# A change to a kernel

A Trainium2 kernel in raw Bass. Each change is traced through the code before it is run; then its result is given, and at the end why.

## The inputs

From the reference program:

~~~python
D_MODEL = 1024
BATCH = 1
SEQ = 256
DEPTH = 2
D_MIX = D_MODEL
DIFF_WIDTH = D_MIX // 2
DSA_WIDTH = D_MIX - DIFF_WIDTH
DIFF_HEADS = 4
DIFF_V_DIM = DIFF_WIDTH // DIFF_HEADS
DIFF_QK_DIM = DIFF_V_DIM // 2
DSA_HEADS = 4
DSA_HEAD_DIM = DSA_WIDTH // DSA_HEADS
IDX_HEADS = 8
IDX_DIM = 64
INDEX_TOPK = 256
ROPE_THETA = 500000.0
ROPE_FRACTION = 4
Q_BLOCK = 128
NORM_EPS = 1e-6
SUBLN_EPS = 1e-5
LN_EPS = 1e-6
SPLIT_SIZES = (
    DIFF_WIDTH, DIFF_WIDTH, DIFF_WIDTH, DIFF_WIDTH,
    DSA_WIDTH, DSA_WIDTH, DSA_WIDTH, DSA_WIDTH,
    IDX_HEADS * IDX_DIM, IDX_DIM, IDX_HEADS,
)
N_IN = sum(SPLIT_SIZES)
SPLIT_OFFSETS = [int(o) for o in np.cumsum(SPLIT_SIZES)[:-1]]
kernel_name = 'hybrid_diffattn_dsa_parallel_heads'
_drawn_inputs = setup_inputs
def setup_inputs(seed: int = 0) -> dict:
    key = jax.random.key(seed)
    ks = jax.random.split(key, 14)
    nrm = jax.random.normal
    f32 = jnp.float32
    return {
        'x': nrm(ks[0], (BATCH, SEQ, D_MODEL), f32),
        'positions': jnp.arange(SEQ, dtype=jnp.int32),
        'pre_norm_w': 1.0 + 0.02 * nrm(ks[1], (DEPTH, D_MODEL), f32),
        'post_norm_w': 1.0 + 0.02 * nrm(ks[2], (DEPTH, D_MODEL), f32),
        'w_in': nrm(ks[3], (DEPTH, D_MODEL, N_IN), f32) * D_MODEL ** -0.5,
        'w_out': nrm(ks[4], (DEPTH, D_MIX, D_MODEL), f32) * D_MIX ** -0.5,
        'lambda_q1': 0.1 * nrm(ks[5], (DEPTH, DIFF_QK_DIM), f32),
        'lambda_k1': 0.1 * nrm(ks[6], (DEPTH, DIFF_QK_DIM), f32),
        'lambda_q2': 0.1 * nrm(ks[7], (DEPTH, DIFF_QK_DIM), f32),
        'lambda_k2': 0.1 * nrm(ks[8], (DEPTH, DIFF_QK_DIM), f32),
        'diff_subln_w': 1.0 + 0.02 * nrm(ks[9], (DEPTH, DIFF_V_DIM), f32),
        'idx_k_norm_w': 1.0 + 0.02 * nrm(ks[10], (DEPTH, IDX_DIM), f32),
        'idx_k_norm_b': 0.02 * nrm(ks[11], (DEPTH, IDX_DIM), f32),
    }
def setup_inputs(seed=0):
    import zlib
    import numpy as np
    out = dict(_drawn_inputs(seed))
    spreads = {}
    factors = {}
    for name, (base, spread) in spreads.items():
        noise = np.random.default_rng([zlib.crc32(name.encode()), seed]).standard_normal(out[name].shape)
        drawn = base * np.exp(spread * noise) if base else spread * noise
        out[name] = __import__('jax').numpy.asarray(drawn.astype(out[name].dtype))
    for name, factor in factors.items():
        out[name] = (out[name] * factor).astype(out[name].dtype)
    return out
~~~

## The kernel

This version passes the check below. Parts that the changes do not touch are left out, as marked.

~~~python
from contextlib import ExitStack
import numpy as np
import concourse.bass as bass
from concourse import mybir
F32 = mybir.dt.float32
F32R = mybir.dt.float32r
I32 = mybir.dt.int32
ALU = mybir.AluOpType
ACT = mybir.ActivationFunctionType
AX = mybir.AxisListType
P = 128
DEPTH = 2
SEQ = 256
D_MODEL = 1024
WIDTH = 512
HEADS = 4
E = WIDTH // HEADS
DIFF_QK = E // 2
IDX_HEADS = 8
IDX_DIM = WIDTH // IDX_HEADS
N_IN = 9 * WIDTH + IDX_DIM + IDX_HEADS
TOPK = min(256, SEQ // 4)
ROPE_THETA = 500000.0
ROPE_FRACTION = 4
NORM_EPS, SUBLN_EPS, LN_EPS = 1e-6, 1e-5, 1e-6
BLOCKS = SEQ // P
# ... lines 27 to 29 left out
SPLIT = WIDTH // 2
CUTS = (slice(0, WIDTH), slice(WIDTH, D_MODEL))
LAST_CUTS = (slice(0, WIDTH), slice(WIDTH, WIDTH + SPLIT), slice(WIDTH + SPLIT, D_MODEL))
WARM_UP = 7
HALF = KT // 2
FREQ_AT = DEPTH * KT + DEPTH + BLOCKS
# ... lines 36 to 48 stand in the diff
RING = 4
assert UNITS % RING == 0
REST = [(c, b) for c in range(2, CHUNKS) for b in range(BLOCKS)]
def order(layer):
    return ([(0, 0), (0, 1), (1, 0), (1, 1)] if layer == 0 else [(0, 0), (1, 0), (0, 1), (1, 1)]) + REST
def place(layer, chunk, b):
    return order(layer).index((chunk, b))
HD = DIFF_QK // ROPE_FRACTION // 2
HS = E // ROPE_FRACTION // 2
NF = HD + HS
PRE_N = FREQ_AT + NF
XT_N = PRE_N + KT * SEQ
ROW = dict(lq1=DIFF_QK, lk1=DIFF_QK, lq2=DIFF_QK, lk2=DIFF_QK, ik_w=IDX_DIM, ik_b=IDX_DIM,
           post=D_MODEL, lam_init=1, one_minus=1)
AT = {}
# ... lines 64 to 72 stand in the diff
S_USES = 15
SCORES_IN_O = (2, 3, 8, 9)
SCORES_IN_S = tuple(j for j in range(S_USES) if j not in SCORES_IN_O)
class Count:
    def __init__(self, sem, per_layer, before=0):
        self.sem, self.per_layer, self.before = sem, per_layer, before
    def at(self, layer, n):
        return layer * self.per_layer + (self.before + n)
def build_trunk(nc, x, x_t, rows, w_in, w_out, scratch, out):
    ctx = ExitStack()
    with ctx:
# ... lines 84 to 89 left out
        def count(name, per_layer, before=0):
            return Count(sem(name), per_layer, before)
# ... lines 92 to 100 left out
        nat = sb("nat", [P, 2, BLOCKS, WIDTH])
# ... lines 102 to 104 left out
        ik2 = sb("ik2", [P, BLOCKS, 2, IDX_DIM])
        iqT = sb("iqT", [P, BLOCKS, HEADS, P])
        ikT = sb("ikT", [P, SEQ])
        dqT = sb("dqT", [P, BLOCKS, HEADS, P])
        dkT = sb("dkT", [P, HEADS, SEQ])
        sqT = sb("sqT", [P, BLOCKS, HEADS, P])
# ... lines 111 to 113 left out
        pT = sb("pT", [P, 3, WIDTH])
# ... lines 115 to 123 left out
        causal = sb("causal", [P, SEQ])
# ... lines 125 to 141 left out
        S = [pb("bank_s0", [P, WIDTH]), pb("bank_s1", [P, WIDTH])]
# ... lines 143 to 159 left out
        proj_done = count("proj_done", GROUPS)
        proj_moved = count("proj_moved", GROUPS)
# ... lines 162 to 170 left out
        t_filled = count("t_filled", T_USES, -T_IK)
        t_drained = count("t_drained", T_USES, -T_IK)
# ... lines 173 to 186 left out
        ik_ready = count("ik_ready", 1)
        h_hi_done = count("h_hi_done", 4, -4)
        h_lo_done = count("h_lo_done", 4, -4)
# ... lines 190 to 199 stand in the diff
        mixn_ready = count("mixn_ready", 4, 2)
        lam_summed = count("lam_summed", 1)
# ... lines 202 to 208 left out
        pool_chain = count("pool_chain", POOL_STEPS)
# ... lines 210 to 213 left out
        def chunk_width(u):
            return WIDTHS[u // 2] if u < IN_UNITS else WIDTH
# ... lines 216 to 249 left out
        def _(sp):
            cuts = [0, x_at(1)] + [x_at(FIRST_TILES * q) for q in range(1, 4)] + [XT_N]
            def put(n, written):
                for i in range(SQUARES):
                    to = scratch[n].rearrange("(j r) a (i c) -> i r a j c", j=SQUARES, i=SQUARES)[i]
                    sp.dma_start(to, squares[i * LANES:(i + 1) * LANES, :].rearrange("r (a j c) -> r a j c", j=SQUARES, c=LANES)).then_inc(written, 16)
            def get(n, dst, landed):
                sp.dma_start(dst[:, :, :, :].rearrange("p b f t -> p (b f) t"), scratch[n]).then_inc(landed, 16)
            def turned(i):
                sp.dma_start(xt[:, cuts[i]:cuts[i + 1]], x_t[:, cuts[i]:cuts[i + 1]]).then_inc(xt_landed[i], 16)
            def first_tile(k, landed):
                sp.dma_start(tile(raw, k), weights(0, 0)[:, k:k + 1, :]).then_inc(landed, 16)
            turned(0)
            turned(1)
            first_tile(1, tile_landed[1])
            turned(2)
            first_tile(2, tile_landed[2])
            first_tile(3, raw_landed[0].sem)
            turned(3)
            sp.dma_start(piece(raw, 1, 0), weights(0, 1)[:, 0:FIRST_TILES, :]).then_inc(piece_landed, 16)
            turned(4)
            sp.dma_start(piece(raw, 1, 1), weights(0, 1)[:, FIRST_TILES:HALF, :]).then_inc(raw_landed[1].sem, 16)
            for u in range(2, RING):
                sp.dma_start(unit(raw, u), weights(0, u)).then_inc(raw_landed[u].sem, 16)
            for b in range(BLOCKS):
# ... lines 275 to 298 stand in the diff
                        sp.dma_start(prm[:, :], rows[0:1, :].to_broadcast([P, ROW_N])).then_inc(prm_landed.sem, 16)
                if layer < DEPTH - 1:
                    for u in range(RING):
                        sp.wait_ge(lo_done.sem, lo_done.at(layer, UNITS - RING + u + 1))
                        sp.dma_start(unit(raw, u), weights(layer + 1, u)).then_inc(raw_landed[u].sem, 16)
                    sp.wait_ge(y_read.sem, y_read.at(layer, 2))
                    sp.dma_start(prm[:, :], rows[layer + 1:layer + 2, :].to_broadcast([P, ROW_N])).then_inc(prm_landed.sem, 16)
            for b in range(BLOCKS):
                cuts = LAST_CUTS if b == 1 else CUTS
                for n, part in enumerate(cuts):
                    sp.wait_ge(x_ready.sem, x_ready.at(DEPTH, 2 * b + n + 1))
                    sp.dma_start(out[0, b * P:(b + 1) * P, part], xres[:, b, part]).then_inc(out_landed, 16)
            sp.wait_ge(out_landed, 16 * (len(CUTS) + len(LAST_CUTS)))
        @block.tensor
        def _(pe):
            def turn_x(layer, b):
                for n in range(2):
                    pe.wait_ge(x_ready.sem, x_ready.at(layer, 2 * b + n + 1))
                    pe.wait_ge(t_drained.sem, t_drained.at(layer, 2 * b + n - 1))
# ... lines 318 to 321 left out
            def body(layer):
                def bank_t(j):
                    if layer or j >= T_IK + 2:
                        pe.wait_ge(t_drained.sem, t_drained.at(layer, j - 1))
# ... lines 326 to 335 left out
                def turn(j, parts):
                    bank = bank_t(j)
                    for n, part in enumerate(parts):
                        mm = pe.transpose(bank[:, n * P:(n + 1) * P], part, ident[:, :])
                    mm.then_inc(t_filled.sem, 1)
                def turn_nat(j, slot, rope):
                    pe.wait_ge(rope_done.sem, rope_done.at(layer, rope))
                    for n in range(2):
                        turn(j + n, [nat[:, slot, b, f * P:(f + 1) * P] for f in (2 * n, 2 * n + 1) for b in range(BLOCKS)])
                def part_of(g, half):
                    chunk, b = order(layer)[g]
# ... lines 347 to 349 left out
                    if layer:
                        pe.wait_ge(h_hi_done.sem, h_hi_done.at(layer, 2 * b + half + 1))
# ... lines 352 to 354 left out
                    if layer:
                        pe.wait_ge(h_lo_done.sem, h_lo_done.at(layer, 2 * b + half + 1))
# ... lines 357 to 419 left out
                def first(g):
                    if layer == 0 and g < 6:
                        pass
                    elif layer == 0 and g < 8:
                        pe.wait_ge(proj_moved.sem, proj_moved.at(layer, g - 5))
                    elif g < 2:
                        pe.wait_ge(y_read.sem, y_read.at(layer, -1))
                    else:
                        pe.wait_ge(proj_moved.sem, proj_moved.at(layer, g - 1))
                    mm = part_of(g, 0)
                    if order(layer)[g][1] == 1:
                        mm.then_inc(first_half_used.sem, 1)
                def second(g):
                    part_of(g, 1).then_inc(proj_done.sem, 1)
# ... lines 434 to 460 left out
                def values(o, b, v, tiles, drained, moved):
                    pe.wait_ge(t_drained.sem, t_drained.at(layer, drained))
                    pe.wait_ge(proj_moved.sem, proj_moved.at(layer, moved))
# ... lines 464 to 474 left out
                def out_part(half, b, n):
# ... lines 476 to 479 left out
                    for j, bank in enumerate(ends if split else Y[b][n:n + 1]):
# ... lines 481 to 487 left out
                        if split and half == 1 and j == 0:
# ... lines 489 to 492 left out
                else:
                    first(0)
                    second(0)
                    first(1)
                    turn_x(layer, 1)
                    second(1)
                for g in range(2, 7):
                    first(g)
                    second(g)
                if layer == 0:
                    pe.wait_ge(proj_moved.sem, proj_moved.at(layer, 4))
                    pe.wait_ge(rope_done.sem, rope_done.at(layer, 1))
                    for n in range(2):
                        for i in range(4):
# ... lines 507 to 538 stand in the diff
                first(14)
                second(14)
                first(15)
                pe.wait_ge(combined.sem, combined.at(layer, 1))
                turn_probs(T_PD0, 6, 0, HEADS)
                diff_scores(10, 1, (2, 3))
                second(15)
                pe.wait_ge(combined.sem, combined.at(layer, 2))
                turn_probs(T_PD1A, 8, 1, 2)
                first(16)
                second(16)
                turn_nat(T_SK, 0, 5)
                first(17)
# ... lines 552 to 558 stand in the diff
                first(18)
                dsa_scores(13, 1, (0, 1))
                dsa_scores(14, 1, (2, 3))
                values(1, 1, v_diff, [[slot(1 + h // 2, 2 * (h % 2) + t) for t in range(2)] for h in range(HEADS)],
                       T_PD1B + 1, place(layer, DV, 1) + 1)
                second(18)
                turn_mix(T_MD0, 0, 0)
                first(19)
                pe.wait_ge(exps_done.sem, exps_done.at(layer, 13 - S_DIFF0))
                turn_probs(T_PS0, 12, 0, HEADS)
                second(19)
                turn_mix(T_MD1, 1, 1)
                values(2, 0, v_dsa, [[slot(0, h)] for h in range(HEADS)], T_PS0 + 1, place(layer, SV, 0) + 1)
                pe.wait_ge(exps_done.sem, exps_done.at(layer, 15 - S_DIFF0))
                turn_probs(T_PS1A, 13, 1, 2)
                pe.wait_ge(t_drained.sem, t_drained.at(layer, T_MD0 + 1))
                out_part(0, 0, 0)
                turn_probs(T_PS1B, 14, 1, 2)
                turn_mix(T_MS0, 0, 2)
                pe.wait_ge(proj_moved.sem, proj_moved.at(layer, GROUPS))
# ... lines 579 to 581 left out
                pe.wait_ge(t_drained.sem, t_drained.at(layer, T_MS0 + 1))
                out_part(1, 0, 0)
                out_part(1, 0, 1).then_inc(y_done.sem, 1)
                pe.wait_ge(t_drained.sem, t_drained.at(layer, T_MD1 + 1))
# ... lines 586 to 588 left out
                pe.wait_ge(t_drained.sem, t_drained.at(layer, T_MS1 + 1))
# ... lines 590 to 600 left out
        def _(act):
            def split_hi(layer, u):
                if u >= RING:
                    v = u - RING
                    if v % 2 == 0:
                        act.wait_ge(first_half_used.sem, first_half_used.at(layer, v // 2 + 1))
                    else:
                        act.wait_ge(proj_done.sem, proj_done.at(layer, place(layer, v // 2, 1) + 1))
                act.wait_ge(raw_landed[u % RING].sem, raw_landed[u % RING].at(layer, 16 * (u // RING + 1)))
                act.activation(unit(w_hi, u), unit(raw, u), ACT.Copy).then_inc(hi_done.sem, 1)
            def x_hi(layer, b):
                for n in range(2):
                    j = 2 * b + n
                    act.wait_ge(t_drained.sem, t_drained.at(layer, j + 1))
                    act.activation(h_hi[:, HALF * n:HALF * (n + 1), b * P:(b + 1) * P],
                                   pT[:, j % 3, :].rearrange("p (k t) -> p k t", k=HALF), ACT.Copy).then_inc(h_hi_done.sem, 1)
# ... lines 617 to 623 left out
            def turned(k):
# ... lines 625 to 628 left out
            def body(layer):
                def move(g):
                    chunk, b = order(layer)[g]
                    bank = bank_of(layer, g)
                    act.wait_ge(proj_done.sem, proj_done.at(layer, g + 1))
                    if chunk == MIXED:
                        act.activation(ikn[:, b, :], bank[:, 0:TAIL_N], ACT.Copy, scale=rx[:, b:b + 1])
                        act.activation(gate[:, b, 0, 0:CUT - TAIL_N], bank[:, TAIL_N:CUT], ACT.Silu,
                                       scale=rx[:, b:b + 1]).then_inc(proj_moved.sem, 1)
                        return
                    dst = {DG: gate[:, b, 0, CUT - TAIL_N:WIDTH], SG: gate[:, b, 1, :], DV: v_diff[:, b, :],
                           SV: v_dsa[:, b, :], IQ: nat[:, 0, b, :], DQ: nat[:, 1, b, :], DK: nat[:, 0, b, :],
                           SQ: nat[:, 1, b, :], SK: nat[:, 0, b, :]}[chunk]
                    if g == place(layer, 0, b):
# ... lines 643 to 652 stand in the diff
                def relu(j):
                    act.wait_ge(s_filled.sem, s_filled.at(layer, j + 1))
                    if j >= 4:
                        act.wait_ge(idx_used.sem, idx_used.at(layer, j - 3))
                    act.activation(pbuf[:, j % 4, :], score_bank(j)[:, :], ACT.Relu).then_inc(s_freed.sem, 1)
# ... lines 658 to 665 left out
                def square_o(b):
                    act.wait_ge(o_filled.sem, o_filled.at(layer, b + 1))
                    for h in range(HEADS):
                        ins = act.activation(mixn[:, b, h * E:(h + 1) * E], O[b][:, h * E:(h + 1) * E], ACT.Square,
                                             accum_out=ms_o[:, HEADS * b + h:HEADS * b + h + 1])
# ... lines 671 to 688 left out
                split_hi(layer, 3)
# ... lines 690 to 692 left out
                if layer == 0:
                    split_hi(layer, 4)
                    split_hi(layer, 5)
                move(0)
                if layer:
                    x_hi(layer, 1)
                move(1)
                if layer:
                    split_hi(layer, 4)
                move(2)
                if layer:
                    split_hi(layer, 5)
                    split_hi(layer, 6)
                move(3)
# ... lines 707 to 723 stand in the diff
                split_hi(layer, 14)
                move(11)
                act.wait_ge(lam_summed.sem, lam_summed.at(layer, 1))
                act.activation(lam_e, lam_s, ACT.Exp).then_inc(lam_exped.sem, 1)
# ... lines 728 to 744 stand in the diff
                exps(12, 0, 4)
                move(17)
                square_o(0)
                split_hi(layer, 21)
# ... lines 749 to 751 left out
                move(18)
                split_hi(layer, 22)
                move(19)
                split_hi(layer, 23)
                square_y(0, 0)
                square_y(0, 1)
                if layer < DEPTH - 1:
                    act.wait_ge(out_unit_used.sem, out_unit_used.at(layer, 1))
                    split_hi(layer + 1, 0)
                    act.wait_ge(out_unit_used.sem, out_unit_used.at(layer, 2))
                    split_hi(layer + 1, 1)
# ... lines 763 to 770 left out
            for c in range(2):
                act.dma_start(corner(raw, c), w_in[0, 0:P, c * SPLIT:(c + 1) * SPLIT]).then_inc(corner_landed[c], 16)
# ... lines 773 to 800 left out
        def _(dve):
            steps = [0]
            def split_lo(layer, u):
                dve.wait_ge(hi_done.sem, hi_done.at(layer, u + 1))
                dve.tensor_tensor(unit(w_lo, u), unit(raw, u), unit(w_hi, u).bitcast(F32), ALU.subtract).then_inc(lo_done.sem, 1)
            def drain_x(layer, b):
                for n in range(2):
# ... lines 808 to 812 left out
                    dve.tensor_tensor(pT[:, j % 3, :].rearrange("p (k t) -> p k t", k=HALF),
                                      T[j % 2][:, :].rearrange("p (k t) -> p k t", k=HALF), w, ALU.mult).then_inc(t_drained.sem, 1)
# ... lines 815 to 820 left out
            def body(layer):
# ... lines 822 to 830 left out
                def drain(j, dst, scale=None):
                    dve.wait_ge(t_filled.sem, t_filled.at(layer, j + 1))
                    if scale is None:
                        ins = dve.tensor_copy(dst, T[j % 2][:, 0:dst.free_size()])
                    else:
                        ins = dve.tensor_scalar(dst, T[j % 2][:, :], scale, None, ALU.mult)
                    ins.then_inc(t_drained.sem, 1)
                def drain_pair(j, dst, scale=None):
                    for n in range(2):
                        drain(j + n, dst[:, 2 * n:2 * n + 2, :].rearrange("p f t -> p (f t)"), scale)
                def turn_squares(slot, rope, done):
                    dve.wait_ge(rope_done.sem, rope_done.at(layer, rope))
                    dve.transpose(squares, nat[:, slot, :, :].rearrange("p b n -> p (b n)")).then_inc(done, 1)
                def drain_mix(j, dst_hi, dst_lo, b, weight=None):
# ... lines 845 to 850 left out
                    else:
                        link(dve.tensor_scalar(dst_hi[part], src, weight, None, ALU.mult))
# ... lines 853 to 859 stand in the diff
                    mark(dve.tensor_scalar(iw.rearrange("p (b h) -> p b h", b=BLOCKS), ikn[:, :, IDX_DIM:IDX_DIM + IDX_HEADS],
                                           IDX_HEADS ** -0.5 * IDX_DIM ** -0.5, None, ALU.mult))
                    settle()
                    for b in range(BLOCKS):
                        ins = dve.bn_aggr(ik_mv[:, 2 * b:2 * b + 2], ik_st[:, 6 * b:6 * b + 6])
# ... lines 865 to 870 stand in the diff
                        mark(dve.tensor_scalar(ik2[:, b, 0, :], ikn[:, b, 0:IDX_DIM], ik_mv[:, 2 * b:2 * b + 1],
                                               ik_r[:, b:b + 1], ALU.subtract, ALU.mult))
                    settle()
                    wide = [P, BLOCKS, IDX_DIM]
                    link(dve.tensor_tensor(k, k, param("ik_w")[:, None, :].to_broadcast(wide), ALU.mult))
                    link(dve.tensor_tensor(k, k, param("ik_b")[:, None, :].to_broadcast(wide), ALU.add))
                    cos = tab[:, 0, :].rearrange("p (b h d) -> p b h d", b=BLOCKS, d=2 * HD)[:, :, 0, :]
                    sin = tab[:, 1, :].rearrange("p (b h d) -> p b h d", b=BLOCKS, d=2 * HD)[:, :, 0, :]
                    c = ik_tmp[:, 0]
                    s = ik_tmp[:, 1]
                    mark(dve.tensor_tensor(c, k[:, :, 0:2 * HD], cos, ALU.mult))
                    mark(dve.tensor_tensor(s[:, :, 0:HD], k[:, :, HD:2 * HD], sin[:, :, 0:HD], ALU.mult))
                    mark(dve.tensor_tensor(s[:, :, HD:2 * HD], k[:, :, 0:HD], sin[:, :, HD:2 * HD], ALU.mult))
                    settle()
                    link(dve.tensor_tensor(k[:, :, 0:2 * HD], c, s, ALU.add))
                    dve.tensor_copy(ik2[:, :, 1, :], k).then_inc(ik_ready.sem, 1)
                def index_sum(j, b, heads):
                    dve.wait_ge(s_freed.sem, s_freed.at(layer, j + 1))
                    n = P * (b + 1)
                    for i, h in enumerate(heads):
                        first = causal[:, P:SEQ] if b == 0 else causal[:, :]
# ... lines 892 to 898 left out
                def choose(b, rounds):
                    for _ in range(rounds):
                        link(dve.max(top8[:, :], work[b][:, :]))
                        link(dve.match_replace(work[b][:, :], top8[:, :], work[b][:, :], TAKEN))
                def mask_unchosen(b):
                    link(dve.tensor_scalar(work[b][:, :], work[b][:, :], TAKEN_ABOVE, NEG, ALU.is_gt, ALU.mult))
                    if b == 0:
                        link(dve.tensor_tensor(work[b][:, :], work[b][:, :], causal[:, P:SEQ], ALU.min))
                def mask_scores(j, b, n_rows, mask):
                    dve.wait_ge(s_filled.sem, s_filled.at(layer, j + 1))
                    if j in (10, 11):
                        dve.wait_ge(t_filled.sem, t_filled.at(layer, T_PD0 + 1))
                    n, r = P * (b + 1), 4 * (j % 4)
                    for i in range(n_rows):
                        ins = dve.tensor_tensor_reduce(pbuf[:, j % 4, i * n:(i + 1) * n], score_bank(j)[:, i * n:(i + 1) * n], mask,
                                                       -1.0, -TAKEN, ALU.add, ALU.min, neg_max[:, r + i:r + i + 1])
                    ins.then_inc(s_freed.sem, 1)
                def combine(j, b, n_heads, kept_at):
                    n, r = P * (b + 1), 4 * (j % 4)
                    dve.wait_ge(exps_done.sem, exps_done.at(layer, j + 2 - S_DIFF0))
                    first, second = sums[:, r:r + n_heads], sums[:, r + 4:r + 4 + n_heads]
                    ratio, kept = inv[:, r + 4:r + 4 + n_heads], sum_sq[:, HEADS * b + kept_at:HEADS * b + kept_at + n_heads]
                    mark(dve.scalar_tensor_tensor(out=kept, in0=first, scalar=E * SUBLN_EPS, in1=first, op0=ALU.mult, op1=ALU.mult))
                    link(dve.reciprocal(ratio, second))
                    link(dve.scalar_tensor_tensor(out=ratio, in0=ratio, scalar=neg_lam, in1=first, op0=ALU.mult, op1=ALU.mult))
                    for i in range(n_heads):
                        p0 = pbuf[:, j % 4, i * n:(i + 1) * n]
                        p1 = pbuf[:, j % 4 + 1, i * n:(i + 1) * n]
                        ins = dve.scalar_tensor_tensor(out=p0, in0=p1, scalar=inv[:, r + 4 + i:r + 5 + i], in1=p0, op0=ALU.mult, op1=ALU.add)
                        if i < n_heads - 1:
                            mark(ins)
                    ins.then_inc(combined.sem, 1)
# ... lines 931 to 947 left out
                def weight_y(b):
# ... lines 949 to 951 left out
                    weigh(Y[b][0], slice(0, WIDTH))
                    if layer == DEPTH - 1 and b == 1:
                        dve.wait_ge(y_squared.sem, y_squared.at(layer, 4))
                        weigh(ends[0], slice(WIDTH, WIDTH + SPLIT))
                        dve.wait_ge(y_squared.sem, y_squared.at(layer, 5))
                        ins = weigh(ends[1], slice(WIDTH + SPLIT, D_MODEL))
                    else:
                        dve.wait_ge(y_squared.sem, y_squared.at(layer, 2 * b + 2))
                        ins = weigh(Y[b][1], slice(WIDTH, D_MODEL))
# ... lines 961 to 967 left out
                split_lo(layer, 3)
                if layer:
# ... lines 970 to 1039 stand in the diff
                split_lo(layer, 20)
                gate_diff(0)
                split_lo(layer, 21)
                mask_scores(13, 1, 2, work[1][:, :])
                mask_scores(14, 1, 2, work[1][:, :])
                dve.wait_ge(subln_ready.sem, subln_ready.at(layer, 1))
                drain_mix(T_MD0, m_hi, m_lo, 0, subln)
                gate_diff(1)
                drain(T_PS0, pT[:, 0, :])
                split_lo(layer, 22)
                drain_mix(T_MD1, m_hi, m_lo, 1, subln)
                drain(T_PS1A, pT[:, 1, :])
                gate_dsa(0)
                drain(T_PS1B, pT[:, 2, :])
                drain_mix(T_MS0, h_hi, h_lo, 0)
                split_lo(layer, 23)
# ... lines 1056 to 1058 left out
                drain_mix(T_MS1, h_hi, h_lo, 1)
# ... lines 1060 to 1097 left out
            split_lo(0, 2)
# ... lines 1099 to 1101 left out
        def _(pool):
# ... lines 1103 to 1110 left out
                pool.tensor_scalar(rd[:, b:b + 1], rx[:, b:b + 1], DIFF_QK ** -0.5, None, ALU.mult)
                pool.tensor_scalar(rs[:, b:b + 1], rx[:, b:b + 1], E ** -0.5, None, ALU.mult).then_inc(rq_ready.sem, 1)
            def settle_setup(ins):
# ... lines 1114 to 1122 stand in the diff
                    for part in range(2):
                        to = slice(part * half, (part + 1) * half)
                        settle_setup(pool.tensor_copy(c[:, :, :, to], cos))
                        settle_setup(pool.tensor_scalar(s[:, :, :, to], sin, (-1.0, 1.0)[part], None, ALU.mult))
            def rotary_angles():
# ... lines 1128 to 1134 left out
                settle_setup(pool.tensor_scalar(whole, ang, 1.0 / (2.0 * np.pi), magic, ALU.mult, ALU.add))
# ... lines 1136 to 1140 left out
                settle_setup(pool.tensor_scalar(arg[:, 1, :], ang, 0.5 * np.pi, None, ALU.add))
# ... lines 1142 to 1144 left out
            def body(layer):
# ... lines 1146 to 1153 left out
                def rope(chunk, heads, half, table):
                    pool.wait_ge(proj_moved.sem, proj_moved.at(layer, place(layer, chunk, 1) + 1))
                    order = (IQ, DQ, DK, SQ, SK).index(chunk)
# ... lines 1157 to 1159 left out
                    v = nat[:, slot, :, :].rearrange("p b (h d) -> p (b h) d", h=heads)
                    cos, sin, c, s = (a.rearrange("p (g d) -> p g d", d=2 * half)
                                      for a in (tab[:, table, :], tab[:, table + 1, :], rt[:, 0, :], rt[:, 1, :]))
                    link(pool.tensor_tensor(c, v[:, :, 0:2 * half], cos, ALU.mult))
                    link(pool.tensor_tensor(s[:, :, 0:half], v[:, :, half:2 * half], sin[:, :, 0:half], ALU.mult))
                    link(pool.tensor_tensor(s[:, :, half:2 * half], v[:, :, 0:half], sin[:, :, half:2 * half], ALU.mult))
# ... lines 1166 to 1173 stand in the diff
                pool.wait_ge(ik_var.sem, ik_var.at(layer, 1))
                link(pool.tensor_scalar(ik_e, ik_mv[:, 1:4:2], LN_EPS, None, ALU.add))
# ... lines 1176 to 1181 stand in the diff
                    pool.wait_ge(o_squared.sem, o_squared.at(layer, b + 1))
                    part = slice(HEADS * b, HEADS * (b + 1))
# ... lines 1184 to 1203 left out
            pool.memset(neg_half, -0.5).then_inc(neg_half_ready, 1)
            settle_setup(pool.memset(causal[:, :], 0.0))
# ... lines 1206 to 1211 stand in the diff
                body(layer)
DVE_STEPS = 81
POOL_STEPS = 22
def kernel(x, positions, pre_norm_w, post_norm_w, w_in, w_out, lambda_q1, lambda_k1, lambda_q2, lambda_k2,
# ... lines 1216 to 1219 left out
    freqs = np.concatenate([np.float32(ROPE_THETA) ** (-np.arange(0, 2 * n, 2, dtype=np.float32) / np.float32(2 * n))
                            for n in (HD, HS)]).astype(np.float32)[None, :]
    init = [0.8 - 0.6 * math.exp(-0.3 * layer) for layer in range(DEPTH)]
    consts = np.array([[v, 1.0 - v] for v in init], np.float32)
# ... lines 1224 to 1230 stand in the diff
        "rows": f(np.concatenate([np.asarray(a) for a in (lambda_q1, lambda_k1, lambda_q2, lambda_k2,
                                                          idx_k_norm_w, idx_k_norm_b, post_norm_w)] + [consts], axis=1)),
        "w_in": f(w_cols), "w_out": f(w_out),
    }
# ... lines 1235 to 1241 stand in the diff
~~~

## The check

Each version is built for the chip and then run in the instruction-level simulator with its race detector on. The run must end, and the outputs must be finite and agree with the reference within bounds. A version can fail by a data race, a semaphore race, a deadlock, NaN or inf, wrong values, a read of memory that it has not written, or a refusal by the build. The simulator fills memory that was never written with NaN and refuses most reads of bytes that still belong to an earlier tile.

## Change 1, to the kernel above

~~~diff
--- before.py
+++ after.py
@@ -36,13 +36,15 @@
 NEG = -1e30
 TAKEN = -3e38
 TAKEN_ABOVE = -2e38
-IQ, MIXED, DG, SG, DQ, DK, SQ, SK, DV, SV = range(10)
-PARTS = (8, 9, 3, 7, 0, 1, 4, 5, 2, 6)
+IQ, MIXED, DQ, DK, DG, SG, SQ, SK, DV, SV = range(10)
 TAIL_N = IDX_DIM + IDX_HEADS
 CUT = (TAIL_N + WIDTH) // 2
 WIDTHS = [CUT if c in (MIXED, DG) else WIDTH for c in range(10)]
 CHUNKS = len(WIDTHS)
 assert sum(WIDTHS) == N_IN
+GATE_CUT = 3 * WIDTH + CUT - TAIL_N
+COLUMNS = ((8 * WIDTH, 9 * WIDTH), (9 * WIDTH, N_IN), (3 * WIDTH, GATE_CUT), (0, WIDTH), (WIDTH, 2 * WIDTH), (GATE_CUT, 4 * WIDTH),
+           (7 * WIDTH, 8 * WIDTH), (4 * WIDTH, 5 * WIDTH), (5 * WIDTH, 6 * WIDTH), (2 * WIDTH, 3 * WIDTH), (6 * WIDTH, 7 * WIDTH))
 IN_UNITS = 2 * CHUNKS
 UNITS = IN_UNITS + 4
 GROUPS = BLOCKS * CHUNKS
@@ -64,9 +66,9 @@
 for _name, _n in ROW.items():
     AT[_name] = (sum(ROW[x] for x in AT), sum(ROW[x] for x in AT) + _n)
 ROW_N = sum(ROW.values())
-T_IK, T_DK, T_PD0, T_PD1A, T_SK, T_PD1B = 4, 5, 7, 8, 9, 11
-T_MD0, T_PS0, T_MD1, T_PS1A, T_PS1B, T_MS0, T_MS1 = 12, 13, 14, 15, 16, 17, 18
-T_USES = 19
+T_IK, T_PD0, T_PD1A, T_SK, T_PD1B = 4, 5, 6, 7, 9
+T_MD0, T_PS0, T_MD1, T_PS1A, T_PS1B, T_MS0, T_MS1 = 10, 11, 12, 13, 14, 15, 16
+T_USES = 17
 LANES = 32
 SQUARES = P // LANES
 S_IDX, S_DIFF0, S_DIFF1, S_DSA0, S_DSA1 = 0, 6, 8, 12, 13
@@ -190,10 +192,10 @@
         rope_done = count("rope_done", 5)
         iq_filled, iq_copied = sem("iq_filled"), sem("iq_copied")
         iq_squares, iq_landed = sem("iq_squares"), sem("iq_landed")
-        dq_squares, sq_squares = count("dq_squares", 1), count("sq_squares", 1)
+        dq_squares, dk_squares, sq_squares = (count(f"{n}_squares", 1) for n in ("dq", "dk", "sq"))
         iq_put = sem("iq_put")
-        dq_put, sq_put = count("dq_put", 16 * SQUARES), count("sq_put", 16 * SQUARES)
-        dq_landed, sq_landed = count("dq_landed", 16), count("sq_landed", 16)
+        dq_put, dk_put, sq_put = (count(f"{n}_put", 16 * SQUARES) for n in ("dq", "dk", "sq"))
+        dq_landed, dk_landed, sq_landed = count("dq_landed", 16), count("dk_landed", 16 * BLOCKS), count("sq_landed", 16)
         rq_ready = count("rq_ready", BLOCKS)
         subln_ready = count("subln_ready", 1)
         combined = count("combined", 3)
@@ -275,24 +277,31 @@
                 sp.dma_start(xres[:, b, :], x[0, b * P:(b + 1) * P, :]).then_inc(x_landed[b], 16)
             for layer in range(DEPTH):
                 for u in range(UNITS - RING):
-                    if layer and u == 8:
+                    if layer and u == 7:
                         sp.wait_ge(iq_squares, 1)
                         put(0, iq_put)
-                    if layer and u == 9:
+                    if layer and u == 8:
                         sp.wait_ge(iq_put, 16 * SQUARES)
                         get(0, iqT, iq_landed)
-                    if u == 13:
+                    if u == 8:
                         sp.wait_ge(dq_squares.sem, dq_squares.at(layer, 1))
                         put(1, dq_put.sem)
-                    if u == 14:
+                    if u == 9:
                         sp.wait_ge(dq_put.sem, dq_put.at(layer, 16 * SQUARES))
                         get(1, dqT, dq_landed.sem)
+                    if u == 11:
+                        sp.wait_ge(dk_squares.sem, dk_squares.at(layer, 1))
+                        put(2, dk_put.sem)
+                    if u == 12:
+                        sp.wait_ge(dk_put.sem, dk_put.at(layer, 16 * SQUARES))
+                        for b in range(BLOCKS):
+                            sp.dma_start(dkT[:, :, b * P:(b + 1) * P], scratch[2][:, b * HEADS:(b + 1) * HEADS, :]).then_inc(dk_landed.sem, 16)
                     if u == 16:
                         sp.wait_ge(sq_squares.sem, sq_squares.at(layer, 1))
-                        put(2, sq_put.sem)
+                        put(3, sq_put.sem)
                     if u == 17:
                         sp.wait_ge(sq_put.sem, sq_put.at(layer, 16 * SQUARES))
-                        get(2, sqT, sq_landed.sem)
+                        get(3, sqT, sq_landed.sem)
                     sp.wait_ge(lo_done.sem, lo_done.at(layer, u + 1))
                     sp.dma_start(unit(raw, u + RING), weights(layer, u + RING)).then_inc(raw_landed[u % RING].sem, 16)
                     if layer == 0 and u == 1:
@@ -507,32 +516,29 @@
                             f, b = 2 * n + i // 2, i % 2
                             mm = pe.transpose(S[n][:, i * P:(i + 1) * P], nat[:, 0, b, f * P:(f + 1) * P], ident[:, :])
                         mm.then_inc(iq_filled, 1)
+                pe.wait_ge(ik_ready.sem, ik_ready.at(layer, 1))
+                turn(T_IK, [ik2[:, b, :, :].rearrange("p t d -> p (t d)") for b in range(BLOCKS)])
                 first(7)
                 second(7)
-                pe.wait_ge(ik_ready.sem, ik_ready.at(layer, 1))
-                turn(T_IK, [ik2[:, b, :, :].rearrange("p t d -> p (t d)") for b in range(BLOCKS)])
-                first(8)
                 pe.wait_ge(t_drained.sem, t_drained.at(layer, T_IK + 1))
                 if layer:
                     pe.wait_ge(iq_landed, 16)
                 else:
                     pe.wait_ge(iq_copied, 2)
+                pe.wait_ge(proj_moved.sem, proj_moved.at(layer, 6))
                 index_logits(0, 0, range(4))
                 index_logits(2, 1, (0, 1))
+                first(8)
                 second(8)
-                first(9)
                 index_logits(4, 1, (2, 3))
-                second(9)
-                first(10)
-                second(10)
-                first(11)
-                second(11)
+                for g in range(9, 12):
+                    first(g)
+                    second(g)
                 first(12)
                 second(12)
-                turn_nat(T_DK, 0, 3)
                 first(13)
-                pe.wait_ge(t_drained.sem, t_drained.at(layer, T_DK + 2))
-                pe.wait_ge(dq_landed.sem, dq_landed.at(layer, dq_landed.per_layer))
+                pe.wait_ge(dq_landed.sem, dq_landed.at(layer, 16))
+                pe.wait_ge(dk_landed.sem, dk_landed.at(layer, 16 * BLOCKS))
                 diff_scores(6, 0, range(HEADS))
                 diff_scores(8, 1, (0, 1))
                 second(13)
@@ -552,7 +558,7 @@
                 pe.wait_ge(combined.sem, combined.at(layer, 3))
                 turn_probs(T_PD1B, 10, 1, 2)
                 pe.wait_ge(t_drained.sem, t_drained.at(layer, T_SK + 2))
-                pe.wait_ge(sq_landed.sem, sq_landed.at(layer, sq_landed.per_layer))
+                pe.wait_ge(sq_landed.sem, sq_landed.at(layer, 16))
                 dsa_scores(12, 0, range(HEADS))
                 values(0, 0, v_diff, [[slot(0, h)] for h in range(HEADS)], T_PD0 + 1, place(layer, DV, 0) + 1)
                 second(17)
@@ -643,10 +649,15 @@
                         act.wait_ge(rx_ready.sem, rx_ready.at(layer, b + 1))
                     if chunk in (DQ, SQ):
                         act.wait_ge(rq_ready.sem, rq_ready.at(layer, b + 1))
-                    if layer and chunk == DK:
-                        act.wait_ge(iq_squares, 1)
+                    if chunk == DK:
+                        if layer:
+                            act.wait_ge(iq_squares, 1)
+                        else:
+                            act.wait_ge(iq_filled, 2)
                     if chunk == SQ:
                         act.wait_ge(dq_squares.sem, dq_squares.at(layer, 1))
+                    if chunk == SK:
+                        act.wait_ge(dk_squares.sem, dk_squares.at(layer, 1))
                     root = {DQ: rd, SQ: rs}.get(chunk, rx)
                     act.activation(dst, bank[:, 0:WIDTHS[chunk]], ACT.Silu if chunk in (DG, SG) else ACT.Copy,
                                    scale=root[:, b:b + 1]).then_inc(proj_moved.sem, 1)
@@ -707,17 +718,17 @@
                 if layer == 0:
                     split_hi(layer, 6)
                 split_hi(layer, 7)
-                for g in range(4, 8):
+                for g in range(4, 7):
                     move(g)
                     split_hi(layer, g + 4)
-                relu(0)
-                relu(1)
+                move(7)
+                for j in range(4):
+                    relu(j)
+                split_hi(layer, 11)
                 move(8)
-                relu(2)
-                relu(3)
-                split_hi(layer, 12)
                 relu(4)
                 relu(5)
+                split_hi(layer, 12)
                 move(9)
                 split_hi(layer, 13)
                 move(10)
@@ -728,17 +739,17 @@
                 split_hi(layer, 15)
                 move(12)
                 split_hi(layer, 16)
+                move(13)
                 exps(6, 0, 4)
                 exps(7, 0, 4)
-                move(13)
                 split_hi(layer, 17)
                 exps(8, 1, 2)
                 exps(9, 1, 2)
                 move(14)
                 split_hi(layer, 18)
+                move(15)
                 exps(10, 1, 2)
                 exps(11, 1, 2)
-                move(15)
                 split_hi(layer, 19)
                 move(16)
                 split_hi(layer, 20)
@@ -853,7 +864,7 @@
                         ins = dve.scalar_tensor_tensor(out=dst_lo[part], in0=src, scalar=weight, in1=dst_hi[part].bitcast(F32),
                                                        op0=ALU.mult, op1=ALU.subtract)
                     ins.then_inc(t_drained.sem, 1)
-                def index_key():
+                def key_stats():
                     dve.wait_ge(proj_moved.sem, proj_moved.at(layer, place(layer, MIXED, 1) + 1))
                     for b in range(BLOCKS):
                         mark(dve.bn_stats(ik_st[:, 6 * b:6 * b + 6], ikn[:, b, 0:IDX_DIM]))
@@ -865,6 +876,7 @@
                         if b == 0:
                             mark(ins)
                     ins.then_inc(ik_var.sem, 1)
+                def index_key():
                     dve.wait_ge(ik_rstd.sem, ik_rstd.at(layer, 1))
                     k = ik2[:, :, 0, :]
                     for b in range(BLOCKS):
@@ -970,70 +982,71 @@
                     drain_x(layer, 1)
                 split_lo(layer, 4)
                 split_lo(layer, 5)
-                split_lo(layer, 6)
+                key_stats()
                 dve.wait_ge(prm_landed.sem, prm_landed.at(layer, 16))
                 lam_a, lam_b = pbuf[:, 0, 0:DIFF_QK], pbuf[:, 0, DIFF_QK:2 * DIFF_QK]
                 mark(dve.tensor_tensor_reduce(lam_a, param("lq1"), param("lk1"), 1.0, 0.0, ALU.mult, ALU.add, lam_s[:, 0:1]))
                 dve.tensor_tensor_reduce(lam_b, param("lq2"), param("lk2"), 1.0, 0.0, ALU.mult, ALU.add, lam_s[:, 1:2]).then_inc(lam_summed.sem, 1)
-                split_lo(layer, 7)
+                split_lo(layer, 6)
                 if layer:
                     turn_squares(0, 1, iq_squares)
-                split_lo(layer, 8)
+                split_lo(layer, 7)
                 index_key()
+                if layer:
+                    dve.wait_ge(iq_put, 16 * SQUARES)
+                turn_squares(1, 2, dq_squares.sem)
                 if layer == 0:
                     for n in range(2):
                         dve.wait_ge(iq_filled, n + 1)
                         dve.tensor_copy(iqT[:, :, 2 * n:2 * n + 2, :].rearrange("p b f t -> p f b t"),
                                         S[n][:, :].rearrange("p (f b t) -> p f b t", f=2, b=BLOCKS)).then_inc(iq_copied, 1)
+                drain(T_IK, ikT[:, :])
+                split_lo(layer, 8)
                 split_lo(layer, 9)
-                drain(T_IK, ikT[:, :])
                 split_lo(layer, 10)
-                split_lo(layer, 11)
                 if layer == 0:
                     dve.wait_ge(causal_ready, 1)
                 index_sum(0, 0, (0, 2, 4, 6))
                 index_sum(1, 0, (1, 3, 5, 7))
+                dve.wait_ge(dq_put.sem, dq_put.at(layer, 16 * SQUARES))
+                turn_squares(0, 3, dk_squares.sem)
                 index_sum(2, 1, (0, 2))
                 index_sum(3, 1, (1, 3))
-                split_lo(layer, 12)
+                split_lo(layer, 11)
                 index_sum(4, 1, (4, 6))
                 index_sum(5, 1, (5, 7))
-                if layer:
-                    dve.wait_ge(iq_put, 16 * SQUARES)
-                turn_squares(1, 2, dq_squares.sem)
                 choose(0, 4)
-                split_lo(layer, 13)
+                split_lo(layer, 12)
                 choose(0, 4)
                 mask_unchosen(0)
+                split_lo(layer, 13)
+                choose(1, 2)
                 split_lo(layer, 14)
-                choose(1, 1)
-                drain_pair(T_DK, dkT)
-                choose(1, 2)
                 split_lo(layer, 15)
                 mask_scores(6, 0, 4, causal[:, P:SEQ])
                 mask_scores(7, 0, 4, causal[:, P:SEQ])
-                choose(1, 2)
+                mask_scores(8, 1, 2, causal[:, :])
+                mask_scores(9, 1, 2, causal[:, :])
                 dve.wait_ge(lam_exped.sem, lam_exped.at(layer, 1))
                 link(dve.tensor_tensor(neg_lam, lam_e[:, 1:2], lam_e[:, 0:1], ALU.subtract))
                 link(dve.tensor_tensor(neg_lam, neg_lam, param("lam_init"), ALU.subtract))
+                choose(1, 2)
                 combine(6, 0, HEADS, 0)
-                mask_scores(8, 1, 2, causal[:, :])
-                mask_scores(9, 1, 2, causal[:, :])
-                dve.wait_ge(dq_put.sem, dq_put.at(layer, 16 * SQUARES))
+                combine(8, 1, 2, 0)
+                dve.wait_ge(dk_put.sem, dk_put.at(layer, 16 * SQUARES))
                 turn_squares(1, 4, sq_squares.sem)
                 split_lo(layer, 16)
-                combine(8, 1, 2, 0)
                 drain(T_PD0, pT[:, 0, :])
                 mask_scores(10, 1, 2, causal[:, :])
                 mask_scores(11, 1, 2, causal[:, :])
+                drain(T_PD1A, pT[:, 1, :])
                 split_lo(layer, 17)
+                combine(10, 1, 2, 2)
                 choose(1, 2)
-                drain(T_PD1A, pT[:, 1, :])
-                combine(10, 1, 2, 2)
-                choose(1, 1)
-                mask_unchosen(1)
                 drain_pair(T_SK, skT)
                 split_lo(layer, 18)
+                choose(1, 2)
+                mask_unchosen(1)
                 drain(T_PD1B, pT[:, 2, :])
                 mask_scores(12, 0, 4, work[0][:, :])
                 split_lo(layer, 19)
@@ -1114,9 +1127,9 @@
                 setup[0] += 1
                 ins.then_inc(pool_setup, 1)
                 pool.wait_ge(pool_setup, setup[0])
-            def rotary_tables():
+            def rotary_tables(*tables):
                 pool.wait_ge(trig_ready, 1)
-                for t, heads, half, at in ((0, IDX_HEADS, HD, 0), (2, HEADS, HS, HD)):
+                for t, heads, half, at in tables:
                     sin, cos = (trig[:, 4 + i, :].rearrange("p (b f) -> p b f", b=BLOCKS)[:, :, None, at:at + half]
                                 .to_broadcast([P, BLOCKS, heads, half]) for i in range(2))
                     c, s = (tab[:, t + i, :].rearrange("p (b h d) -> p b h d", b=BLOCKS, h=heads) for i in range(2))
@@ -1166,8 +1179,6 @@
                     pool.tensor_tensor(v[:, :, 0:2 * half], c, s, ALU.add).then_inc(rope_done.sem, 1)
                 if layer:
                     root_x(layer, 1)
-                else:
-                    rotary_tables()
                 rope(IQ, IDX_HEADS, HD, 0)
                 pool.wait_ge(prm_landed.sem, prm_landed.at(layer, 16))
                 pool.tensor_scalar(subln, subln_in[:, layer:layer + 1], param("one_minus"), E ** 0.5, ALU.mult, ALU.mult).then_inc(subln_ready.sem, 1)
@@ -1176,6 +1187,8 @@
                 pool.tensor_tensor(ik_r, ik_e, neg_half[:, 0:2], ALU.pow).then_inc(ik_rstd.sem, 1)
                 rope(DQ, 2 * HEADS, HD, 0)
                 rope(DK, 2 * HEADS, HD, 0)
+                if layer == 0:
+                    rotary_tables((2, HEADS, HS, HD))
                 rope(SQ, HEADS, HS, 2)
                 rope(SK, HEADS, HS, 2)
                 for b in range(BLOCKS):
@@ -1206,6 +1219,7 @@
             pool.affine_select(out=causal[:, P:SEQ], in_=causal[:, P:SEQ], compare_op=ALU.is_ge, fill=NEG,
                                base=0, pattern=[[-1, P]], channel_multiplier=1).then_inc(causal_ready, 1)
             rotary_angles()
+            rotary_tables((0, IDX_HEADS, HD, 0))
             root_x(0, 0)
             root_x(0, 1)
             for layer in range(DEPTH):
@@ -1224,7 +1238,7 @@
     f = np.ascontiguousarray
     x_t = np.asarray(x).reshape(SEQ, KT, P).transpose(2, 1, 0).reshape(P, KT * SEQ)
     pos = f(np.asarray(positions).reshape(BLOCKS, P).T).view(np.float32)
-    w_cols = np.concatenate([np.asarray(w_in)[:, :, p * WIDTH:min((p + 1) * WIDTH, N_IN)] for p in PARTS], axis=2)
+    w_cols = np.concatenate([np.asarray(w_in)[:, :, a:z] for a, z in COLUMNS], axis=2)
     arrays = {
         "x": f(x), "x_t": f(np.concatenate([np.asarray(pre_norm_w).reshape(DEPTH * KT, P).T, np.asarray(diff_subln_w).T, pos,
                                                         np.broadcast_to(freqs, (P, NF)), x_t], axis=1)),
@@ -1235,7 +1249,7 @@
     nc = bacc.Bacc("TRN2", target_bir_lowering=False, num_devices=1)
     args = [nc.dram_tensor(f"in_{name}", a.shape, mybir.dt.from_np(a.dtype), kind="ExternalInput").ap() for name, a in arrays.items()]
     result = nc.dram_tensor("out", (1, SEQ, D_MODEL), F32, kind="ExternalOutput").ap()
-    scratch = [nc.dram_tensor(f"turned{i}", (P, BLOCKS * HEADS, P), F32).ap() for i in range(3)]
+    scratch = [nc.dram_tensor(f"turned{i}", (P, BLOCKS * HEADS, P), F32).ap() for i in range(4)]
     build_trunk(nc, *args, scratch, result)
     r = run_bass_kernel_spmd(nc, [{f"in_{name}": a for name, a in arrays.items()}], core_ids=[0])
     return r.results[0]["out"]
~~~

### Trace

1. Hunks in order.
   - Constants: chunk order becomes IQ, MIXED, DQ, DK, DG, SG, SQ, SK, DV, SV. `COLUMNS` replaces `PARTS`.
   - T indices: T_DK is dropped, later ones fall by 2, `T_USES = 17`.
   - Semaphores: `dk_squares`, `dk_put`, `dk_landed` (32 per layer) added.
   - SP: put/get points move, DK is turned through `scratch[2]`, SQ uses `scratch[3]`.
   - PE: T_IK earlier, `index_logits` before `first(8)`, a wait on `proj_moved` 6, T_DK gone, wait on `dk_landed`.
   - ACT: new waits for DK and SK moves; relu, exps and move order.
   - DVE: `key_stats` split off, new order of squares, choose, mask, combine.
   - Pool: `rotary_tables` in two calls. Host: `w_cols`, four scratch tensors.

2. Columns. CUT = (72+512)/2 = 292. MIXED takes (4608, 4680), 72 wide, then (1536, 1756), 220 wide: 292. DG takes (1756, 2048), 292, and `gate[:, b, 0, CUT - TAIL_N:WIDTH]` is 220..512, also 292. DQ 0, DK 512, SG 3584, SQ 2048, SK 2560, DV 1024, SV 3072 match the old PARTS mapping by name. WIDTHS sum to N_IN. The `weights` helper is left out; `chunk_width` shows that it goes by WIDTHS.

3. T banks. All indices from T_PD0 on fall by an even 2, so `T[j % 2]` keeps its bank. Layer 0 makes 13 uses (4..16); layer 1's j=0 expects 17-4+1 = 14, consistent. T_PD0=5 skips bank_t's first wait in layer 0 (5 < 6); bank 1 had no printed T use there. T_PD1A=6 waits for T_IK's drain, T_SK=7 for T_PD0's, 8 for T_PD1A's, and T_PD1B=9 for use 7's. Lines 326 to 335 are left out.

4. Does `index_logits` before `first(8)` lose bank protection in layer 0? `first` lets g<6 run without waits and makes g6, g7 wait for moves 1, 2, so g2..g5 sit in other banks. The S transposes wait for moves 4. Scores 2 and 3 lie in O; the old cover was `first(8)`'s wait for 7. The new wait for 6 covers g4 and g5. `bank_of` is left out, but six moves cover every early group beyond the reused pair. S is also covered by `iq_copied` 2.

5. Early deadlock check. ACT `split_hi(8)` needs first_half_used 3, `first(5)`; `split_hi(9)` needs proj_done 6; `split_hi(10)` needs use 4, `first(7)`. PE reaches `first(7)` after `ik_ready`, which DVE gives after `split_lo(7)`; `split_hi(7)` was issued before `move(4)`. `key_stats` waits for move 4, `move(3)`, whose products use only units 0 to 3. Layer 0 `move(6)` waits for `iq_filled` 2, whose transposes need moves 4 and rope 1 only. No cycle.

6. DQ path. DVE `turn_squares(1, 2)` needs rope 2, so moves 6, done before `split_hi(10)`. In layer 1 it also waits for iq_put 64; SP puts IQ at u=7, having needed lo_done 7, and DVE has passed `split_lo(7)`. SP at u=8 waits for iq_put, then dq_squares, both before it asks for lo_done 9. Order agrees.

7. DK path. `turn_squares(0, 3)` waits for dq_put 64 (squares reuse) and rope 3, so moves 8. ACT does `move(7)` before any relu, so index_sum(0) cannot block it. PE's logits 4 need relu 0 and 1; relu 4 needs idx_used 1, given before this wait. SP at u=11 needs lo_done 11 beforehand, which `split_lo(10)` has given. At u=12 it waits for dk_put 64, then issues two DMAs of [128, 4, 128]. The scratch index is b*4+f as `get` flattens it, so `dkT[:, f, b*P + t]` gets what the former drain put there. The wait is for 32, the full sum of both; the Trainium skill's DMA page says only full counts show landing, which this meets.

8. Nat reuse. Slot 0: DK overwrites IQ after iq_filled 2 or iq_squares; SK overwrites DK after dk_squares. Slot 1: SQ after dq_squares. Squares: SQ's turn waits for dk_put 64. Each closes by a printed wait. scratch[2] and dkT in layer 1 are rewritten only after layer 1's dk_squares, long after PE's layer 0 use.

9. Middle trip. `move(12)` needs `second(12)`, `split_hi(16)` needs `first(13)`, `move(13)` needs `second(13)`. PE has diff_scores 6 and 8 between; they need dk_landed and freed S and O scores, all from relu 0..5. ACT then runs exps 6 and 7, which need mask 6 and 7. DVE masks 6..9 before `lam_exped`, given after `move(11)`. `combine(8)` needs exps 8 and 9, behind `split_hi(17)`: raw unit 17 comes at SP u=13, lo_done 14, already passed. SP at u=12 needed dk_put and lo_done 13. Fine.

10. Later trip. `turn_squares(1, 4)` needs moves 14, now before the exps. T_PD0 needs combined 1; mask 10 needs T_PD0 filled. T_PD1A needs combined 2 and `second(15)`. `first(15)` needs moves 14 and lo 15, and `split_hi(18)` needs `first(15)`; `combine(10)` needs exps 10 and 11 after `move(15)`. DVE drains T_PD1A before `split_lo(17)`; PE needs unit 17 only at `second(16)`, after T_PD1A. T_SK needs rope 5, moves 16. SP at u=16 waits for sq_squares, which precedes `split_lo(16)`. No cycle.

11. pbuf slots. 6→2, 7→3, 8→0, 9→1: four distinct slots, so masks 8 and 9 before combine(6) overwrite nothing live; index_sum had finished with 0 and 1. Mask 10 rewrites slot 2 after T_PD0's wait, and mask 11 slot 3 after combine(6).

12. DVE step count. choose(0) runs 8 rounds, choose(1) 2+2+2+2 = 8, as before 1+2+2+2+1. Splitting index_key changes no mark, so 81 holds. Its ik_mv read still waits for ik_rstd, behind ik_var.

13. Pool tables. Table 0 is now built before `root_x(0, 0)`, after `trig_ready`. Could ACT wait for rx_ready in `move(0)` before making trig? No printed ACT line after `move(0)` makes it, and the old rope 1 also depended on it; its producer is left out. Tables 2 and 3 are built after rope(DK), before rope(SQ), and every write is settled. index_key reads only tab 0 and 1. The late call rereads `trig`, whose allocation is left out; whether rope's `rt` or another buffer shares it cannot be seen.

14. Forecast. Every printed wait closes. The riskiest new access is the DMA into dkT before `diff_scores(6, ...)`, closed by the wait `dk_landed.at(layer, 16 * BLOCKS)`. The remaining doubt lies in unseen `bank_of`, bank_t and `trig` lines. A pass is expected.

Verdict before the run: it passes the check (chance of passing: 80 in 100).

### Result

The version passed the check.

## Why change 1 passed

A near version failed with a data race:

~~~text
RaceCondition: Single-core race (core 0)
WRITE(nat) without proper synchronization with prior op READ(nat) which is Pool instruction #40, but this WRITE is only synchronized with Pool instructions through #38.
Prior Instruction I-3327 :  PL TensorTensor wait:S[pool_chain]>=1 out=[dt.float32@rt_set+256:[[512, 128], [16, 16], [1, 8]]] in=[dt.float32@nat_set+8:[[2048, 128], [64, 16], [1, 8]], dt.float32@tab_set+256:[[1024, 128], [16, 16], [1, 8]]] op=AluOpType.mult  update:S[pool_chain]++1
[cut]
~~~

From that version to this one:

~~~diff
--- before.py
+++ after.py
@@ -650,6 +650,9 @@
                     if chunk in (DQ, SQ):
                         act.wait_ge(rq_ready.sem, rq_ready.at(layer, b + 1))
-                    if layer and chunk == DK:
-                        act.wait_ge(iq_squares, 1)
+                    if chunk == DK:
+                        if layer:
+                            act.wait_ge(iq_squares, 1)
+                        else:
+                            act.wait_ge(iq_filled, 2)
                     if chunk == SQ:
                         act.wait_ge(dq_squares.sem, dq_squares.at(layer, 1))
~~~

The tightest place is slot 0 of `nat` in layer 0. The new order makes DK groups 6 and 7, so `move(6)` overwrites what `rope(IQ, IDX_HEADS, HD, 0)` reads.

Its other wait, for `proj_done` 7, does not help: PE issues `second(6)` before it waits for `rope_done` 1. The new `act.wait_ge(iq_filled, 2)` does. The PE transposes that raise `iq_filled` start after `rope_done` 1, so 2 covers both the Pool accesses and PE's own reads of slot 0. Layer 1 has `iq_squares`, whose DVE transpose also follows rope 1.

The near version waited only `if layer`. Its message names a Pool read at `nat_set+8` with 16 groups of 8 at step 64, after `pool_chain>=1`, using `tab_set+256`. That is the second multiply of layer 0's rope of IQ. The message as printed does not name the writing instruction, but the added lines stand before layer 0's DK moves, `move(6)` and `move(7)`, the first ACT writes of slot 0 after those of IQ, and with them the run passes, so the writer is one of these two.

In the kernel before the change DK was groups 10 and 11. ACT first ran relus, which follow index logits that PE issued after `iq_copied` 2, itself behind `iq_filled`.

The rule, from the message and the skill's architecture page, is that engines are ordered only through semaphores.

The trace in hindsight. The forecast was right. Step 8 decided it ("DK overwrites IQ after iq_filled 2 or iq_squares"), with step 5 supplying that the transposes behind `iq_filled` need rope 1. It did not spell out that the wait also covers Pool's reads, and the last step named the DMA into `dkT` as the riskiest access instead.

Steps 3 and 4 leaned on the left-out lines of `bank_t` and on the unprinted `bank_of`, step 7 on the unprinted `index_logits` and the left-out lines of `index_sum`, and step 13 on the allocation and producer of `trig`. The pass settles those doubts for the simulator only; a chip was not run.

To carry over. When a reorder makes a buffer slot's next write come earlier, list the slot's readers on every engine and find, for each layer branch, the wait that puts the write after them. Waits that the old order passed on the way, such as those before the relus here, no longer count.
